# A change to a kernel

A Trainium2 kernel in raw Bass. Each change is traced through the code before it is run; then its result is given, and at the end why.

## The inputs

From the reference program:

~~~python
D_MODEL = 1024
BATCH = 1
SEQ = 1024
DEPTH = 1
DEC_BATCH = 8
DEC_SEQ = 8
PAST_LEN = 256
PAGE_SIZE = 128
D_MIX = D_MODEL
D_CONV = D_MIX // 2
CONV_W = 3
N_HEADS = 8
HEAD_DIM = (D_MIX - D_CONV) // N_HEADS
N_IDX_HEADS = 8
IDX_DIM = 64
TOPK_MAX = 256
Q_BLOCK = 128
ROPE_THETA = 10000.0
N_MEM = 256
MEM_HEADS = 4
MEM_HEAD_DIM = D_MODEL // MEM_HEADS
D_FF = 2816
EPS = 1e-6
ATTN_SCALE = HEAD_DIM ** -0.5
MEM_SCALE = MEM_HEAD_DIM ** -0.5
IDX_SCALE = (N_IDX_HEADS * IDX_DIM) ** -0.5
PROJ_SIZES = (D_CONV, D_CONV, D_CONV, N_HEADS * HEAD_DIM, N_HEADS * HEAD_DIM, N_HEADS * HEAD_DIM, N_IDX_HEADS * IDX_DIM, IDX_DIM, N_IDX_HEADS)
D_IN = 3 * D_CONV + 3 * N_HEADS * HEAD_DIM + N_IDX_HEADS * IDX_DIM + IDX_DIM + N_IDX_HEADS
kernel_name = 'hybrid_conv_dsa_memory_convffn_step'
~~~

The reference program's inputs, by name, type and shape:

~~~text
x_prompt: float32 [1, 1024, 1024]
x_sample: float32 [8, 8, 1024]
cache_k: float32 [1, 20, 128, 8, 64]
cache_v: float32 [1, 20, 128, 8, 64]
cache_idx_k: float32 [1, 20, 128, 64]
state_conv_mix: float32 [1, 8, 2, 512]
state_conv_ffn: float32 [1, 8, 2, 2816]
cache_mem_k: float32 [1, 8, 256, 4, 256]
cache_mem_v: float32 [1, 8, 256, 4, 256]
page_table: int32 [8, 2]
mem_prompt: float32 [1, 256, 1024]
g_mix: float32 [1, 1024]
w_in: float32 [1, 1024, 3656]
conv_mix_w: float32 [1, 3, 512]
q_norm_g: float32 [1, 64]
k_norm_g: float32 [1, 64]
w_out: float32 [1, 1024, 1024]
g_mem: float32 [1, 1024]
g_mem_src: float32 [1, 1024]
w_q_mem: float32 [1, 1024, 1024]
w_kv_mem: float32 [1, 1024, 2048]
mq_norm_g: float32 [1, 256]
mk_norm_g: float32 [1, 256]
w_o_mem: float32 [1, 1024, 1024]
g_ffn: float32 [1, 1024]
w_gu: float32 [1, 1024, 5632]
conv_ffn_w: float32 [1, 3, 2816]
conv_ffn_b: float32 [1, 2816]
w_down: float32 [1, 2816, 1024]
~~~

## The kernel

This version passes the check below. Parts that the changes do not touch are left out, as marked.

~~~python
from contextlib import ExitStack
import math
import numpy as np
import concourse.bass as bass
from concourse import mybir
F32 = mybir.dt.float32
F16 = mybir.dt.float16
BF16 = mybir.dt.bfloat16
I32 = mybir.dt.int32
I8 = mybir.dt.int8
ALU = mybir.AluOpType
ACT = mybir.ActivationFunctionType
AX = mybir.AxisListType
P = 128
D = 1024
KT = D // P
SEQ = 1024
DEC_B, DEC_T = 8, 8
NS = DEC_B * DEC_T
T = SEQ + NS
NT = 9
# ... lines 22 to 25 left out
H, HD = 8, 64
# ... lines 27 to 34 left out
FT = DFF // P
# ... lines 36 to 58 left out
def token_chunks():
# ... lines 60 to 75 stand in the diff
        on |= {"mk_rt": ("s2_rt", 2 * NT), "q7_rt": ("s2_rt", 2 * NT + 4), "q7_ss": ("mk_ss", 4)}
        for k in range(2):
            on |= {f"mkb_ld{k}": (f"kb_ld{k}", 128), f"mvb_ld{k}": (f"vb_ld{k}", 128),
# ... lines 79 to 85 stand in the diff
               "l8_ev": ("l6_ev", 2 * NT), "mkb_tp": ("kb_tp", 16), "mkb_ev": ("kb_ev", 16),
               "q7_tp": ("s2_tp", 4 * NT), "q7_te": ("s2_te", 4 * NT), "q7_raw": ("s2_raw", 4 * NT),
               "q7_n": ("s2_roped", 4 * NT), "ffnst_tp": ("mixst_tp", 1), "ffnst_ev": ("mixst_ev", 1)}
        for what, a in (("qk", 32), ("exp", 64), ("nm", 0), ("pv", 64)):
            on[f"ma_{what}"] = (f"at_{what}", a)
        on |= {"mk_lo": ("s2_lo", 34), "q7_lo": ("s2_lo", 38), "mkb_lo": ("sa_nm", DEC_B), "ma_plo": ("sa_p", DEC_B),
               "idx_ld": ("turns_ld", 32), "xp_ld": ("turns_ld", 32 + 32 * DEC_B * NPG), "h_moved": ("conv_lo", NC_T), "kb_lo": ("s3_acc", 48), "sa_plo": ("ws_ev", 1), "sv_hi": ("conv_t", 12), "sv_lo": ("conv_u", 4),
# ... lines 93 to 99 stand in the diff
                sems[name] = ctx.enter_context(nc.semaphore(name))
            return sems[name]
        def upto(name, count):
            return on.get(name, (name, 0))[1] + count
# ... lines 104 to 129 left out
        arena = sb("arena", [P, at // 4], F32)
        def view(region, shift, shape, dt=F32, parts=P):
            size = {F32: 4, I32: 4, F16: 2, BF16: 2, I8: 1}[dt]
            n = int(np.prod(shape))
            a = (off[region] + shift) // 4
            v = arena[0:parts, a:a + n * size // 4]
            if dt != F32:
                v = v.bitcast(dt)
            if len(shape) == 2:
                v = v.rearrange("p (a b) -> p a b", a=shape[0])
            if len(shape) == 3:
                v = v.rearrange("p (a b c) -> p a b c", a=shape[0], b=shape[1])
            return v
# ... lines 143 to 168 left out
        qi_ht = view("QK", ib + 8448, [DEC_B, NS])
# ... lines 170 to 197 left out
        memx = view("XM", 0, [2, D])
# ... lines 199 to 216 left out
        svp_hi = [view("QI", 1024 * k, [2, MD], F16) for k in range(DEC_B)]
        svp_lo = [view(r, 1024 * k, [2, MD], BF16) for r in ("KI", "SQ") for k in range(4)]
        ms_rows = view("W", 45056, [2 * NS])
        sp_hi, sp_lo = view("W", 47616, [2 * NS], F16), view("W", 47872, [2 * NS], BF16)
# ... lines 221 to 227 stand in the diff
        f21 = view("H", 6 * HB, [KH, 512])
        fs_hi, fs_lo = view("H", 8 * HB, [FT, NS], F16), view("H", 8 * HB + FT * NS * 2, [FT, NS], BF16)
# ... lines 230 to 233 left out
        s_hi, s_lo = token_sums(F16, 0), token_sums(BF16, 4 * 2 * TC * 2)
# ... lines 235 to 241 left out
        fw_hi = view("W", 32768, [7, 512], F16)
# ... lines 243 to 246 left out
        gs = gate_s[:, SB0:SB0 + DEC_B * STR].rearrange("p (b c) -> p b c", c=STR)
# ... lines 248 to 253 stand in the diff
        c_sum = view("XA", 164352, [4, 4, 512])
        cs_sum = view("XA", 197120, [2, 256])
        pieces = [view("XA", a, [512]) for a in (203776, 205824, 207872, 209920, 199168)] + \
            [mqkg[:, :, :].rearrange("p a b -> p (a b)"), turns[:, 0:16, :].rearrange("p a b -> p (a b)")]
        s3_part = gb[:, :].rearrange("p (a b) -> p a b", a=2)
# ... lines 259 to 261 left out
        class Weights:
# ... lines 263 to 272 left out
            def s(self, what):
                return sem(self.n(what))
            def load(self, e, n):
                src, width = self.chunks[n]
                for half in range(2):
                    if n >= 1:
                        e.wait_ge(sem(self.n("lo")), upto(self.n("lo"), 2 * (n - 1) + half + 1))
# ... lines 280 to 287 left out
            def split_hi(self, e, n, halves=(0, 1)):
# ... lines 289 to 292 left out
                before = self.used(n - 2) if n >= 2 else None
                if before:
                    e.wait_ge(sem(before[0]), upto(*before))
                for half in halves:
                    e.wait_ge(sem(self.n(f"ld{half}")), upto(self.n(f"ld{half}"), 16 * loads))
                    e.activation(self.high(n)[:, 4 * half:4 * half + 4, :], wst[half][:, :, 0:width],
                                 ACT.Copy).then_inc(self.s("hi"), 1)
            def split_lo(self, e, n, halves=(0, 1)):
                src, width = self.chunks[n]
                for half in halves:
                    e.wait_ge(sem(self.n("hi")), upto(self.n("hi"), 2 * n + half + 1))
# ... lines 304 to 306 left out
                    x.then_inc(self.s("lo"), 1)
            def ready(self, e, n):
                e.wait_ge(sem(self.n("lo")), upto(self.n("lo"), 2 * (n + 1)))
        w_in, w_out = io["w_in"][0], io["w_out"][0]
        w_kv, w_q, w_o = io["w_kv_mem"][0], io["w_q_mem"][0], io["w_o_mem"][0]
        w_gu, w_down = io["w_gu"][0], io["w_down"][0]
        A_QI, A_KI, A_V, A_CONV, A_Q, A_K = 0, 1, 2, 3, 7, 8
# ... lines 314 to 325 left out
        class Norm:
# ... lines 327 to 332 left out
            def s(self, what):
                return sem(self.n(what))
            def bank(self, j):
                return 6 if self.name == "nm" else 4 + 2 * (j % 2)
            def act_root(self, e, j):
# ... lines 338 to 340 left out
                if self.junk is None:
                    out = PS[0:n, b:b + 2, :].rearrange("p a b -> p (a b)")
                    if j >= 2:
                        e.wait_ge(sem(self.n("lo")), upto(self.n("lo"), j - 1))
                else:
                    out = self.junk[0:n, :]
                e.activation(out, self.src(j), ACT.Square,
                             accum_out=stat[0:n, j:j + 1]).then_inc(self.s("ss"), 1)
                e.wait_ge(sem(self.n("ss")), upto(self.n("ss"), j + 1))
                e.activation(stat[0:n, 16 + j:17 + j], stat[0:n, j:j + 1], ACT.Sqrt, bias=eps[0:n, :],
                             scale=1.0 / D).then_inc(self.s("rt"), 1)
            def dve_norm(self, e, j, out):
                n = self.tiles[j]
                e.wait_ge(sem(self.n("rt")), upto(self.n("rt"), j + 1))
                e.reciprocal(stat[0:n, 32 + j:33 + j], stat[0:n, 16 + j:17 + j]).then_inc(self.s("rc"), 1)
                e.wait_ge(sem(self.n("rc")), upto(self.n("rc"), j + 1))
                e.scalar_tensor_tensor(out(j), self.src(j), stat[0:n, 32 + j:33 + j], self.gain[0:n, :],
                                       ALU.mult, ALU.mult).then_inc(self.s("xn"), 1)
            def pe_turn(self, e, j, out):
# ... lines 360 to 362 left out
                if self.junk is not None and j >= 2:
                    e.wait_ge(sem(self.n("lo")), upto(self.n("lo"), j - 1))
# ... lines 365 to 367 left out
                t.then_inc(self.s("tp"), 1)
# ... lines 369 to 375 left out
            def act_hi(self, e, j):
                e.wait_ge(sem(self.n("tp")), upto(self.n("tp"), j + 1))
                t, hi, lo = self.parts(j)
                e.activation(hi, t, ACT.Copy).then_inc(self.s("hi"), 1)
            def dve_lo(self, e, j):
                e.wait_ge(sem(self.n("hi")), upto(self.n("hi"), j + 1))
                t, hi, lo = self.parts(j)
                e.tensor_tensor(lo, t, hi, ALU.subtract).then_inc(self.s("lo"), 1)
        tiles = [rows(j) for j in range(NT)]
        N1 = Norm("n1", tiles, lambda j: h[0:rows(j), j, :], xa_hi, xa_lo,
                  lambda e, j: e.wait_ge(sem(f"x_ld{x_group(j)}"), 16 if j < 3 else 48),
# ... lines 387 to 398 left out
        NI1 = 2 * NT
# ... lines 400 to 413 left out
        def value_done(m):
            return values_upto(m) // KT
# ... lines 416 to 478 left out
        NM = Norm("nm", [P, P], lambda j: memx[:, j, :], xm_hi, xm_lo,
                  lambda e, j: e.wait_ge(sem("memx_ld"), 32), gain=g_src)
# ... lines 481 to 486 left out
        rx_void = view("RX", 512, [5 * P], F16)
        rx_junk = [view("KI", shift, [(i + 1) * P], I8) for i, shift in zip(RADIX[RDVE:], (2496, 576, 1472))]
        tie = view("SQ", 0, [SEQ], F16)
        tie_rank = view("SQ", 2 * SEQ, [SEQ], F16)
        xnorm = view("QI", 0, [2, D])
# ... lines 492 to 497 stand in the diff
        LEFT = [(f11_hi, f11_lo), (x1_hi, x1_lo), (f12_hi, f12_lo), (f11_hi, f11_lo), (f22_hi, f22_lo), (x1_hi, x1_lo),
                (f11_hi, f11_lo)]
        LEFT_SUM = {P5: 0, P6: 1, P7: 2, P3: 3}
        CHAIN = (P1, P6, P7)
        BANKS = [(6, 7, 2, 3) if i in CHAIN else (4, 5, 0, 1) for i in range(7)]
        C11, C21, C12, C22 = range(4)
        ADDED = [(C11,), (C12, C22), (C11,), (C12,), (C21,), (C21, C22), (C12,)]
        SAMPLES = {P1: (0, (0, 1)), P5: (0, (1,)), P2: (KH, (0,)), P3: (KH, (1,))}
        DOWN = [(i, t) for i in range(6) for t in [0, 1, 2, 3] + [4] * (i in SAMPLES)] + [(P3, t) for t in (4, 0, 1, 2, 3)]
        def down_bank(i, t):
            return BANKS[i][t] if t < 4 else 5
        def bank_used(n):
# ... lines 510 to 529 stand in the diff
            if n >= 4:
                e.wait_ge(sem("mvs_lo"), upto("mvs_lo", n - 3))
# ... lines 532 to 534 left out
        def store_block(e, c, t0, t1):
            th, nh = c % 2, c // 2
            e.dma_start(io["o_yp"][0, th * 512 + t0 * P:th * 512 + t1 * P, nh * 512:(nh + 1) * 512]
                        .rearrange("(t p) d -> p t d", p=P), c_sum[:, c, t0:t1, :]).then_inc(sem("y_st"), 16)
        def store_samples(e, nh):
            for g in range(2):
                c0 = nh * 512 + g * 256
                e.dma_start(ys[:, c0:c0 + 256], cs_sum[g * NS:(g + 1) * NS, nh, :]).then_inc(sem("y_st"), 16)
        @block.sync
        def _(e):
            def const(dst, src):
                e.dma_start(dst, src).then_inc(sem("const"), 16)
            def first(dst, src):
                e.dma_start(dst, src).then_inc(sem("first"), 16)
            def turns(dst, src):
                e.dma_start(dst, src.rearrange("(j p) d -> p j d", p=P)).then_inc(sem("turns_ld"), 16)
            for j in range(NT):
                e.dma_start(h[0:rows(j), j, :], dram_rows([io["x_prompt"][0], xs], j)).then_inc(sem(f"x_ld{x_group(j)}"), 16)
# ... lines 553 to 590 left out
            store_roped(A_KI, range(NB - 1, NT))
# ... lines 592 to 602 stand in the diff
                for n in range(4 * j, 4 * j + 4) if j < 4 else ():
                    for twice in range(2):
# ... lines 605 to 612 stand in the diff
                e.dma_start(kpage[:, n % 2, :],
# ... lines 614 to 641 left out
            e.dma_start(io["o_cmp"][0, 0], mixst[16:18, :]).then_inc(sem("st_out"), 16)
            e.dma_start(io["o_cms"][0].rearrange("b t d -> (b t) d"), mixst[0:16, :]).then_inc(sem("st_out"), 16)
# ... lines 644 to 677 left out
            for j in range(NT):
                c0 = 512 if j else 0
                e.dma_start(h[0:rows(j), j, c0:D], dram_rows([io["x_prompt"][0], xs], j)[:, c0:D]
                            ).then_inc(sem(f"x2_ld{x_group(j)}"), 16)
# ... lines 682 to 720 left out
            for half in range(2):
                e.wait_ge(sem("fw_sum"), upto("fw_sum", 5 * FT))
                e.wait_ge(sem("fw_lo"), 7 * (FT - 1) + ((M5 if half == 0 else M7) + 1))
                ks = first_half(half)
                e.dma_start(dst[:, ks.start:ks.stop, :],
                            w_down[ks.start * P:ks.stop * P, 0:512].rearrange("(k p) n -> p k n", p=P)
# ... lines 727 to 747 stand in the diff
            e.wait_ge(sem("sw_ev"), item_end(P7) + 1)
            store_samples(e, 1)
            for t in range(4):
                e.wait_ge(sem("sw_ev"), item_end(P7) + 2 + t)
                store_block(e, C12, t, t + 1)
            e.wait_ge(sem("st_out"), 64)
# ... lines 754 to 791 left out
        def lin_samples(e, bank, x_hi, x_lo, wh, wl, ks, last=KT - 1):
# ... lines 793 to 805 left out
        def _(e):
            e.wait_ge(sem("first"), 16 * FIRSTS)
# ... lines 808 to 827 left out
            def project_item(L):
                c, j = ITEMS[L]
                w = A.chunks[c][1]
                if L == 0:
# ... lines 832 to 841 left out
                    mm.then_inc(sem("s2_mm"), 1)
# ... lines 843 to 851 left out
                mm.then_inc(sem("s2_mm"), 1)
            def value_step(j, k):
# ... lines 854 to 859 left out
                if j == NB:
                    mm = lin_samples(e, 4 + j % 4, lambda k: xa_hi[:, k, :], lambda k: xa_lo[:, k, :],
                                     A.high(A_V)[:, k:k + 1, :], A.low(A_V)[:, k:k + 1, :], [k])
                    if k == KT - 1:
                        mm.then_inc(sem("v_mm"), 1)
# ... lines 865 to 870 left out
                if k == KT - 1:
                    mm.then_inc(sem("v_mm"), 1)
            N1.pe_turn(e, 0, lambda j: h[0:rows(j), j, :])
            def turn_states():
# ... lines 875 to 879 left out
                t.then_inc(sem("st_tp"), 1)
# ... lines 881 to 923 left out
            e.wait_ge(sem("qi_ht"), 9)
# ... lines 925 to 1041 left out
                mm.then_inc(sem("sv_used"), 1)
# ... lines 1043 to 1058 left out
                        e.wait_ge(sem("q_ht"), 4)
# ... lines 1060 to 1351 left out
            def product(f, i, halves):
                for q in range(4):
                    k = slice(q * P, (q + 1) * P)
                    for w, s in ((fw_hi, s_hi), (fw_hi, s_lo), (fw_lo, s_hi)):
                        first, last = q == 0 and w is fw_hi and s is s_hi, q == 3 and w is fw_lo
# ... lines 1357 to 1368 left out
            for f in range(FT):
                for i in range(7):
                    if f == 0 and i in SUMMED:
                        e.wait_ge(sem("n3_clo"), upto("n3_clo", 20 + SUMMED.index(i) + 1))
# ... lines 1373 to 1388 left out
            def left_ready(i, k):
                if i == P1 and k == 0:
                    e.wait_ge(sem("f_lo"), KH)
# ... lines 1392 to 1394 left out
                if i in LEFT_SUM:
                    e.wait_ge(sem("as_lo"), upto("as_lo", KH * LEFT_SUM[i] + k + 1))
            def right_ready(i, k):
                if i == P1 and k == 0:
# ... lines 1399 to 1406 stand in the diff
                for k in range(KH):
                    if first:
                        left_ready(i, k)
                        right_ready(i, k)
                    e.matmul(out, xh[:, k, cols], wh[:, k, :], start=(k == 0 and i not in (P6, P7)), stop=False,
# ... lines 1412 to 1415 left out
                mm.then_inc(sem("sw_mm"), 1)
            def down_samples(i, first):
# ... lines 1418 to 1426 left out
                mm.then_inc(sem("sw_mm"), 1)
# ... lines 1428 to 1432 left out
            for n, (i, t) in enumerate(DOWN):
# ... lines 1434 to 1437 left out
                if (i, t) == (P1, 4):
                    e.wait_ge(sem("ffnst_ev"), upto("ffnst_ev", 2))
                if bank_used(n):
                    e.wait_ge(sem("sw_ev"), bank_used(n))
# ... lines 1442 to 1447 left out
                    e.wait_ge(sem("f_st"), FT)
# ... lines 1449 to 1451 left out
                if (i, t) == (P1, 3):
                    e.wait_ge(sem("ffnst_ev"), upto("ffnst_ev", 1))
                    turn_ffn_states(16, FT)
        @block.scalar
        def _(e):
            def copy(out, in_, name, **kw):
                e.activation(out, in_, ACT.Copy, **kw).then_inc(sem(name), 1)
# ... lines 1459 to 1478 left out
            def item_square(L):
                n = rows(ITEMS[L][1])
                e.wait_ge(sem("s2_mm"), L + 1)
# ... lines 1482 to 1499 left out
            steps = [0]
            def sign_step():
                if steps[0] == BITS:
                    return
                e.wait_ge(sem("rx_cand"), steps[0] + 1)
# ... lines 1505 to 1514 left out
            for L in range(NI1 + 2):
                if L < NI1:
# ... lines 1517 to 1524 left out
                    e.wait_ge(sem("s2_mm"), L + 1)
# ... lines 1526 to 1537 left out
            e.wait_ge(sem("st_tp"), 1)
            copy(mix_sw[:, :, :].rearrange("p a b -> p (a b)"), PS[:, 6, 0:NC_T * 20], "st_ev")
            copy(ffn_sw[:, :, :].rearrange("p a b -> p (a b)"), PS[:, 7, 0:FT * 20], "st_ev")
            def value_out(j):
                n = rows(j)
                e.wait_ge(sem("v_mm"), j + 1)
                if j >= 2:
                    e.wait_ge(sem(f"v_st{j % 2}"), 16 * (j // 2))
                    e.wait_ge(sem("v_lo"), j - 1)
                for to, name in ((v_f32[0:n, j % 2, :], "v_f32"), (v_hi[0:n, j, :], "v_ev")):
# ... lines 1548 to 1556 stand in the diff
                if m >= 2:
                    e.wait_ge(sem("s3_acc"), m - 1)
# ... lines 1559 to 1561 left out
            for j in range(value_done(ND - 2), NT):
                value_out(j)
            copy(kiTb[:, :, PAST:S_KEYS], kiT_s[:, :].rearrange("p (b c) -> p b c", c=DEC_T), "ik_ev")
            for half in range(2):
                e.wait_ge(sem("ik_tp"), half + 1)
# ... lines 1567 to 1574 stand in the diff
                if t == 0 and g == 0:
                    if f >= 1:
                        e.wait_ge(sem("conv_lo"), f)
                e.wait_ge(sem("s4_mm"), x + 1)
                copy((cb_s, cc_s, ch_s)[g][:, t0:t0 + tn], PS[:, x % 8, 0:tn], "s4_ev")
                if t == 0 and g == 0:
# ... lines 1581 to 1586 stand in the diff
                    for tap, out in enumerate((cc_s, ch_s, tap2)):
# ... lines 1588 to 1599 left out
            for L in range(NI1 + 2, NI + TURN_LAG):
# ... lines 1601 to 1604 left out
                if L == NI1 + NT + 2:
                    e.wait_ge(sem("s2_mm"), NI1 + NT)
# ... lines 1607 to 1643 left out
            def value_hi(b):
                for pg in range(NPG):
                    e.wait_ge(sem(f"vb_ld{pg}"), 16 * (b + 1))
                    if b >= 2:
                        e.wait_ge(sem("sv_used"), b - 1)
                    copy(vs_hi[:, b % 2, pg, :], vpage[:, pg, :], "sv_hi")
            memory_out(0)
            for b in range(DEC_B + 1):
# ... lines 1652 to 1657 left out
                if b == 0:
                    e.wait_ge(sem("s2_mm"), NI)
                    B.split_hi(e, 1)
                    e.wait_ge(sem("st_out"), 32)
# ... lines 1662 to 1676 left out
                if b >= 1:
                    q = b - 1
                    e.wait_ge(sem("sa_tt"), q + 1)
                    if q >= 2:
                        e.wait_ge(sem("sv_used"), q - 1)
# ... lines 1682 to 1687 left out
            e.wait_ge(sem("sv_used"), DEC_B)
# ... lines 1689 to 1830 left out
            def weight_hi(f, i):
# ... lines 1832 to 1835 left out
                else:
                    e.wait_ge(sem("fw_sum"), upto("fw_sum", 5 * f + WSUMMED.index(i) + 1))
# ... lines 1838 to 1854 left out
            def token_singles(g):
                b11, b12, b21, b22 = turned(g)
# ... lines 1857 to 1882 left out
            def down_hi(half):
                e.wait_ge(sem(f"dw_ld{half}"), upto(f"dw_ld{half}", 16))
                ks = first_half(half)
# ... lines 1886 to 1926 left out
            def left_hi(n):
                a, k = STEPS[n]
                to = f11_hi if a % 2 else x1_hi
                e.wait_ge(sem("as_sum"), upto("as_sum", n + 1))
                if k == 0 and a >= 1:
# ... lines 1932 to 1946 stand in the diff
                e.dma_start(c_sum[:, c, :, :], h3[th * 512:(th + 1) * 512, nh * 512:(nh + 1) * 512]
                            .rearrange("(t p) d -> p t d", p=P)).then_inc(sem(f"rs_ld{nh}"), 16)
            for w in range(6):
                for k in range(KH):
                    if w == 0 and k == 2:
                        e.wait_ge(sem("f_lo"), FT - 1)
                        e.wait_ge(sem("f_lo_last"), upto("f_lo_last", 1))
                        e.wait_ge(sem("f_st"), FT)
                        residual_block(C11)
                        residual_block(C21)
                        for nh in range(2):
                            for g in range(2):
                                c0 = nh * 512 + g * 256
                                e.dma_start(cs_sum[g * NS:(g + 1) * NS, nh, :], h3[SEQ:T, c0:c0 + 256]
                                            ).then_inc(sem("rs_ld0"), 16)
                    if w == 0 and k == 6:
# ... lines 1963 to 1966 left out
                        x.then_inc(sem("ffnst_ev"), 1)
                    if w == 1 and k == 3:
                        e.wait_ge(sem("st_out"), 64)
                        residual_block(C12)
                        residual_block(C22)
# ... lines 1972 to 1978 stand in the diff
        @block.vector
        def _(e):
# ... lines 1981 to 1984 left out
            e.wait_ge(sem("first"), 16 * FIRSTS)
# ... lines 1986 to 2059 left out
            def item_lo(L):
# ... lines 2061 to 2065 left out
                if j == NB:
                    hi, lo = {A_Q: (qs_hi, qs_lo), A_K: (ks_hi, ks_lo)}[c]
                    e.tensor_tensor(lo[:, :, :], bank[:, :, 0:NS], hi[:, :, :], ALU.subtract).then_inc(sem("s2_lo"), 1)
                elif c in (A_Q, A_K):
                    hi, lo = {A_Q: (q_hi, q_lo), A_K: (k_hi, k_lo)}[c]
# ... lines 2071 to 2096 left out
            e.wait_ge(sem("selc"), 48)
# ... lines 2098 to 2243 left out
                        e.wait_ge(sem("s2_mm"), NI)
# ... lines 2245 to 2303 left out
            e.wait_ge(sem("st_out"), 32)
# ... lines 2305 to 2453 left out
            def token_sum(g, first, end):
                b11, b12, b21, b22 = turned(g)
# ... lines 2456 to 2526 left out
                    e.wait_ge(sem("f_st"), f)
# ... lines 2528 to 2560 left out
            def left_sum(n):
                a, k = STEPS[n]
                s = f21[:, k, :]
                if n == 0:
                    e.wait_ge(sem("f_lo"), FT - 1)
                    e.wait_ge(sem("f_lo_last"), upto("f_lo_last", 1))
# ... lines 2567 to 2572 stand in the diff
                if a == 2:
                    t = s3_part[:, k % 2, :]
                    e.wait_ge(sem("as_lo"), upto("as_lo", n - 1))
                    link(e.tensor_tensor(t, f22_hi[:, k, :], s, ALU.subtract))
                    e.tensor_tensor(t, t, f22_lo[:, k, :], ALU.add).then_inc(sem("as_sum"), 1)
# ... lines 2578 to 2593 stand in the diff
                e.wait_ge(sem("rs_ld0"), upto("rs_ld0", 16 * 6))
                if i >= P5:
                    e.wait_ge(sem("rs_ld1"), upto("rs_ld1", 32))
                if t < 4:
                    for c in ADDED[i]:
                        x = e.tensor_tensor(c_sum[:, c, t, :], PS[:, down_bank(i, t), :], c_sum[:, c, t, :], ALU.add)
                else:
                    for c in SAMPLES[i][1]:
                        x = e.tensor_tensor(cs_sum[:, c, :], PS[:, down_bank(i, t), 0:256], cs_sum[:, c, :], ALU.add)
                x.then_inc(sem("sw_ev"), 1)
# ... lines 2604 to 2622 stand in the diff
        def _(e):
# ... lines 2624 to 2639 left out
            e.memset(qi_ht[:, :, :], 0.0).then_inc(sem("qi_ht"), 1)
            e.wait_ge(sem("qi_ht"), 1)
            by_head(lambda hh: qi_ht, qiT_s, "qi_ht")
            e.wait_ge(sem("qi_ht"), H + 1)
# ... lines 2644 to 2647 left out
                return v[:, SB0:SB0 + DEC_B * STR].rearrange("p (b c) -> p b c", c=STR)[:, :, 0:DEC_T]
# ... lines 2649 to 2654 stand in the diff
                e.wait_ge(sem("v_ev"), j + 1)
                e.tensor_tensor(v_lo[0:n, j, :], v_f32[0:n, j % 2, :], v_hi[0:n, j, :], ALU.subtract
# ... lines 2657 to 2664 stand in the diff
                e.tensor_copy(us[:, :, 0:2], mix_sw[:, f, 0:16].rearrange("p (b c) -> p b c", c=2))
# ... lines 2666 to 2709 left out
            for odd in range(2):
                for out, src in ((qm_hi, qs_hi), (qm_lo, qs_lo)):
                    e.tensor_copy(masked_blocks(out, odd), src[odd * HD:(odd + 1) * HD, :, :].rearrange(
                        "p a (b c) -> p a b c", c=DEC_T)).then_inc(sem("q_ht"), 1)
            e.wait_ge(sem("q_ht"), 4)
# ... lines 2715 to 2770 left out
            for f in range(FT):
# ... lines 2772 to 2783 left out
                e.tensor_copy(g_state[:, f, 16:18], gate_s[:, SEQ:SEQ + 2]).then_inc(sem("f_st"), 1)
                weight_lo(f + 1, M7)
# ... lines 2786 to 2811 stand in the diff
          "g_ffn", "w_gu", "conv_ffn_w", "conv_ffn_b", "w_down"]
OUTPUTS = [("o_yp", (1, SEQ, D)), ("o_ys", (DEC_B, DEC_T, D)), ("o_kp", (1, 1, SEQ, H, HD)),
           ("o_vp", (1, 1, SEQ, H, HD)), ("o_ikp", (1, 1, SEQ, HD)), ("o_cmp", (1, 1, 2, DC)),
           ("o_cfp", (1, 1, 2, DFF)), ("o_mk", (1, 1, NMEM, MH, MD)), ("o_mv", (1, 1, NMEM, MH, MD)),
           ("o_ks", (1, DEC_B, DEC_T, H, HD)), ("o_vs", (1, DEC_B, DEC_T, H, HD)), ("o_iks", (1, DEC_B, DEC_T, HD)),
           ("o_cms", (1, DEC_B, 2, DC)), ("o_cfs", (1, DEC_B, 2, DFF))]
# ... lines 2818 to 2837 left out
def kernel(**inputs):
# ... lines 2839 to 2843 left out
    io = {name: nc.dram_tensor(name, a.shape, mybir.dt.from_np(a.dtype), kind="ExternalInput").ap()
          for name, a in arrays.items()}
    for name, shape in OUTPUTS:
        io[name] = nc.dram_tensor(name, shape, F32, kind="ExternalOutput").ap()
# ... lines 2848 to 2850 left out
~~~

## The check

Each version is built for the chip and then run in the instruction-level simulator with its race detector on. The run must end, and the outputs must be finite and agree with the reference within bounds. A version can fail by a data race, a semaphore race, a deadlock, NaN or inf, wrong values, a read of memory that it has not written, or a refusal by the build. The simulator fills memory that was never written with NaN and refuses most reads of bytes that still belong to an earlier tile.

## Change 1, to the kernel above

~~~diff
--- before.py
+++ after.py
@@ -60,16 +60,20 @@
     return [(0, 512), (512, 512), (1024, NS)]
 def x_group(j):
     return j if j < 3 else 2 + j // 3
+KH = FT // 2
 def topk_cols(i):
     return sum((k + 1) * P for k in range(2, i))
 def build(nc, io):
     ctx = ExitStack()
     with ctx:
         sems = {}
-        on = {}
+        on = {"tw_sum": ("n1_ss", NT), "tw_hi": ("n1_rt", NT), "tw_lo": ("n1_rc", NT), "tw_st": ("n1_tp", NT),
+              "tw_ld0": ("x_ld0", 16), "tw_ld1": ("x_ld1", 16)}
+        between = {"ss": 4 * KH, "rt": 4 * KH, "rc": 4 * KH, "tp": 32 * KH}
         for what in ("ss", "rt", "rc", "xn", "tp", "hi", "lo"):
-            on |= {f"nm_{what}": (f"n1_{what}", NT), f"n2_{what}": (f"n1_{what}", NT + 2),
-                   f"n3_{what}": (f"n1_{what}", 2 * NT + 2)}
+            b = NT + between.get(what, 0)
+            on |= {f"nm_{what}": (f"n1_{what}", b), f"n2_{what}": (f"n1_{what}", b + 2),
+                   f"n3_{what}": (f"n1_{what}", b + NT + 2)}
         on |= {"qm_zero": ("n1_xn", NT + 2), "n2_xn": ("n1_xn", NT + 3), "n3_xn": ("n1_xn", 2 * NT + 3)}
         for what, a, b in (("hi", 18, 34), ("lo", 18, 34), ("ld0", 272, 400), ("ld1", 272, 400)):
             on |= {f"wb_{what}": (f"wa_{what}", a), f"wc_{what}": (f"wa_{what}", b)}
@@ -79,7 +83,7 @@
                    f"dw_ld{k}": (f"vb_ld{k}", 256)}
         on |= {"f_t": ("s4_ev", 36), "n3_chi": ("s3_relu", 48), "n3_cs": ("s2_ss", 18), "fw_sum": ("topk", 7),
                "as_sum": ("sd_mm", DEC_B), "as_hi": ("sd_sum", DEC_B), "as_lo": ("sa_tt", DEC_B),
-               "ws_sum": ("sv_used", DEC_B), "ws_hi": ("v_mm", NT), "ws_lo": ("q_ht", 4), "ws_part": ("qi_ht", H + 1),
+               "tz_ld": ("sv_used", DEC_B), "ws_hi": ("v_mm", NT), "ws_lo": ("q_ht", 4),
                "rs_ld0": ("selc", 48), "rs_ld1": ("sel_ld", 16), "f_c22": ("rx_cand", 33), "n3_clo": ("v_lo", 9), "f_r": ("at_max", 64), "f_part": ("at_n", NB),
                "fw_ps": ("conv_hi", 6), "f_lo_last": ("dw_lo_first", 1)}
         on |= {"dw_hi": ("fw_hi", 7 * FT), "dw_lo": ("fw_lo", 7 * FT), "l8_mm": ("l6_mm", 2 * NT),
@@ -93,7 +97,7 @@
                "mvs_hi": ("sa_exp", DEC_B), "mvs_lo": ("conv_u", 20), "ms_raw": ("sa_pte", 2 * DEC_B),
                "ms_rt": ("sa_qk", DEC_B), "s2_gn": ("w_relu", DEC_B), "ms_plo": ("w_relu", DEC_B + 2 * NT), "mv_hi": ("conv_hi", NC_T)}
         for k in range(5):
-            on[f"x2_ld{k}"] = (f"x_ld{k}", 16 if k < 3 else 48)
+            on[f"x2_ld{k}"] = (f"x_ld{k}", 16 + 32 * len(range(k, KH, 2)) if k < 2 else 16 if k < 3 else 48)
         def sem(name):
             name = on.get(name, (name, 0))[0]
             if name not in sems:
@@ -221,7 +225,7 @@
         mp_s = view("W", 48128, [NMEM], parts=NS)
         st_mix = view("QK", 0, [DC], parts=20)
         st_ffn = view("QK", 2048, [DFF], parts=20)
-        KH, HB = FT // 2, FT // 2 * 512 * 2
+        HB = KH * 512 * 2
         f11_hi, f11_lo = view("H", 0, [KH, 512], F16), view("H", HB, [KH, 512], BF16)
         f12_hi, f12_lo = view("H", 2 * HB, [KH, 512], F16), view("H", 3 * HB, [KH, 512], BF16)
         f22_hi, f22_lo = view("H", 4 * HB, [KH, 512], F16), view("H", 5 * HB, [KH, 512], BF16)
@@ -248,6 +252,8 @@
         conv_own = conv_s[:, SB0:SB0 + DEC_B * STR].rearrange("p (b c) -> p b c", c=STR)[:, :, 0:DEC_T]
         combos, plain = view("QI", 8192, [5, 4, P]), view("KI", 1024, [2, 4, P])
         dst = view("W", 2304, [KH, 512])
+        tw_in = [view("QK", 8192 * b, [2, 2, 512]) for b in range(2)]
+        tw_hi, tw_lo = view("XM", 0, [4, 512], F16), view("XM", 4096, [4, 512], BF16)
         z_hi = [view("XA", 0, [KH, 512], F16), view("XA", 141824, [KH, 512], F16)]
         z_lo = [view("XA", HB, [KH, 512], BF16), view("XA", 141824 + HB, [KH, 512], BF16)]
         x1_hi, x1_lo = view("XA", 2 * HB, [KH, 512], F16), view("XA", 130560, [KH, 512], BF16)
@@ -492,6 +498,8 @@
         xnorm2 = view("XA", KT * T * 2 + NC_T * T * 2, [2, D])
         mixst = view("KI", 1024, [DC], parts=18)
         ffnst = view("XA", 164352 + 16384, [DFF], parts=18)
+        tw_dram = [nc.dram_tensor("tw_hi_scratch", [4, P, KH, 512], F16, kind="Internal").ap(),
+                   nc.dram_tensor("tw_lo_scratch", [4, P, KH, 512], BF16, kind="Internal").ap()]
         h3 = nc.dram_tensor("h3_scratch", [T, D], F32, kind="Internal").ap()
         FIRSTS, CONSTS = 2, 13
         P1, P5, P2, P6, P4, P7, P3 = range(7)
@@ -510,20 +518,19 @@
             return max([m + 1 for m in range(n) if down_bank(*DOWN[m]) == down_bank(*DOWN[n])] or [0])
         def item_end(i):
             return max(n + 1 for n, it in enumerate(DOWN) if it[0] == i)
-        W_BLOCKS = {P5: ((0, 1), (0, 0)), P2: ((1, 0),), P6: ((1, 1),), P4: ((1, 0),), P7: ((1, 1), (0, 1)), P3: ((1, 1),)}
-        PIECES = [(i, k, kh, nh) for i in range(1, 7) for k in range(KH) for kh, nh in W_BLOCKS[i]]
+        PIECES = [(i, k) for i in (P2, P3) for k in range(KH)]
+        W_BLOCK = {P2: (1, 0), P3: (1, 1)}
         NPIECE = len(pieces)
-        def piece(i, k, n=0):
-            return pieces[PIECES.index((i, k, *W_BLOCKS[i][n])) % NPIECE]
-        def piece_loaded(e, i, k, n=0):
-            x = PIECES.index((i, k, *W_BLOCKS[i][n]))
+        T_ORDER = [P5, P6, P4, P7]
+        T_AT = (0, 1, 3, 2)
+        TW = {P5: 0, P7: 1, P6: 2, P4: 3}
+        def piece(i, k):
+            return pieces[PIECES.index((i, k)) % NPIECE]
+        def piece_loaded(e, i, k):
+            x = PIECES.index((i, k))
             e.wait_ge(sem(f"ws_ld{x % NPIECE}"), 16 * (x // NPIECE + 1))
-        def right(i, k):
-            return KH * (i - 1) + k + 1
         STEPS = [(a, k) for a in range(4) for k in range(KH)]
         STEP_ENDS = [0, 11, 17, 22, 28, 37, 44, 44]
-        def sum_count(i, k):
-            return KH * (P5, P6, P4, P7).index(i) + k + 1
         def first_half(half):
             return range(6) if half == 0 else range(6, KH)
         def memory_value_page(e, n):
@@ -592,11 +599,23 @@
             A.load(e, 3)
             e.wait_ge(sem("const"), 16 * CONSTS)
             pages = [e.value_load(pts[0:1, n:n + 1], min_val=0, max_val=N_POOL - 1) for n in range(DEC_B * NPG)]
+            def sum_load(k):
+                if k >= 2:
+                    e.wait_ge(sem("tw_lo"), upto("tw_lo", 4 * (k - 1)))
+                for kh in range(2):
+                    e.dma_start(tw_in[k % 2][:, kh, :, :].rearrange("p a b -> p (a b)"),
+                                w_down[(kh * KH + k) * P:(kh * KH + k + 1) * P, :]).then_inc(sem(f"tw_ld{k % 2}"), 16)
+            def sum_store(k):
+                e.wait_ge(sem("tw_lo"), upto("tw_lo", 4 * (k + 1)))
+                for to, x in zip(tw_dram, (tw_hi, tw_lo)):
+                    e.dma_start(to[:, :, k, :].rearrange("i p n -> p i n"), x[:, :, :]).then_inc(sem("tw_st"), 16)
+            e.wait_ge(sem("st_tp"), 1)
+            e.wait_ge(sem("n1_ss"), NT)
+            sum_load(0)
+            sum_load(1)
             e.wait_ge(sem("s2_tp"), NI1)
             for k in range(3):
                 e.wait_ge(sem(f"s2_st{k}"), 16 * len([m for m in STORED if m % 3 == k and m < NI1]))
-            for j in range(2):
-                e.dma_start(memx[:, j, :], io["mem_prompt"][0, j * P:(j + 1) * P, :]).then_inc(sem("memx_ld"), 16)
             for j in range(NT):
                 e.wait_ge(sem("v_f32"), j + 1)
                 e.dma_start(dram_rows(new_v, j), v_f32[0:rows(j), j % 2, :]).then_inc(sem(f"v_st{j % 2}"), 16)
@@ -605,8 +624,18 @@
                         e.dma_start(idx_raw[:, n, twice * HD:(twice + 1) * HD],
                                     io["cache_idx_k"][0][bass.ds(pages[n], 1)].rearrange("a p d -> (a p) d")
                                     ).then_inc(sem("idx_ld"), 16)
-            for n in range(4, 9):
+                if j in (2, 4, 6, 8):
+                    sum_store(j // 2 - 1)
+                    sum_load(j // 2 + 1)
+            for n, ks in zip(range(4, 9), ((4, 5), (6, 7), (8,), (9,), (10,))):
                 A.load(e, n)
+                for k in ks:
+                    sum_store(k)
+                    if k + 2 < KH:
+                        sum_load(k + 2)
+            e.wait_ge(sem("tw_st"), upto("tw_st", 32 * KH))
+            for j in range(2):
+                e.dma_start(memx[:, j, :], io["mem_prompt"][0, j * P:(j + 1) * P, :]).then_inc(sem("memx_ld"), 16)
             def key_page(n):
                 if n >= 2:
                     e.wait_ge(sem("kb_tp"), n - 1)
@@ -727,21 +756,35 @@
                             ).then_inc(sem(f"dw_ld{half}"), 16)
             e.wait_ge(sem("gu_mm"), 7 * FT)
             e.wait_ge(sem("fw_lo"), 7 * FT)
-            for x, (i, k, kh, nh) in enumerate(PIECES):
-                if k == 0 and (kh, nh) == W_BLOCKS[i][0]:
-                    if i == P2:
-                        e.wait_ge(sem("ffnst_ev"), upto("ffnst_ev", 2))
-                        e.dma_start(io["o_cfp"][0, 0], ffnst[16:18, :]).then_inc(sem("st_out"), 16)
-                        e.dma_start(io["o_cfs"][0].rearrange("b t d -> (b t) d"), ffnst[0:16, :]).then_inc(sem("st_out"), 16)
-                    if i == P7:
-                        e.wait_ge(sem("sw_ev"), item_end(P2))
-                        store_block(e, C11, 0, 4)
-                        store_samples(e, 0)
-                if x >= NPIECE:
-                    before = PIECES[x - NPIECE]
-                    e.wait_ge(sem("ws_lo"), upto("ws_lo", right(before[0], before[1])))
-                e.dma_start(pieces[x % NPIECE], w_down[(kh * KH + k) * P:(kh * KH + k + 1) * P, nh * 512:(nh + 1) * 512]
-                            ).then_inc(sem(f"ws_ld{x % NPIECE}"), 16)
+            e.wait_ge(sem("tw_st"), upto("tw_st", 32 * KH))
+            def sums_load(i):
+                for z, x in zip((z_hi, z_lo), tw_dram):
+                    e.dma_start(z[i % 2][:, :, :], x[TW[i]]).then_inc(sem("tz_ld"), 16)
+            def pieces_load(i, ks):
+                for k in ks:
+                    x = PIECES.index((i, k))
+                    if x >= NPIECE:
+                        e.wait_ge(sem("ws_lo"), upto("ws_lo", x - NPIECE + 1))
+                    (kh, nh) = W_BLOCK[i]
+                    e.dma_start(pieces[x % NPIECE], w_down[(kh * KH + k) * P:(kh * KH + k + 1) * P, nh * 512:(nh + 1) * 512]
+                                ).then_inc(sem(f"ws_ld{x % NPIECE}"), 16)
+            e.wait_ge(sem("dw_lo_first"), 1)
+            e.wait_ge(sem("dw_lo"), upto("dw_lo", 1))
+            sums_load(P5)
+            pieces_load(P2, range(KH))
+            e.wait_ge(sem("ffnst_ev"), upto("ffnst_ev", 2))
+            e.dma_start(io["o_cfp"][0, 0], ffnst[16:18, :]).then_inc(sem("st_out"), 16)
+            e.dma_start(io["o_cfs"][0].rearrange("b t d -> (b t) d"), ffnst[0:16, :]).then_inc(sem("st_out"), 16)
+            e.wait_ge(sem("sw_mm"), item_end(P5))
+            sums_load(P6)
+            e.wait_ge(sem("sw_mm"), item_end(P2))
+            sums_load(P4)
+            e.wait_ge(sem("sw_ev"), item_end(P2))
+            store_block(e, C11, 0, 4)
+            store_samples(e, 0)
+            e.wait_ge(sem("sw_mm"), item_end(P6))
+            sums_load(P7)
+            pieces_load(P3, range(KH))
             e.wait_ge(sem("sw_ev"), item_end(P7))
             store_block(e, C21, 0, 4)
             store_block(e, C22, 0, 4)
@@ -1399,8 +1442,10 @@
                     e.wait_ge(sem("dw_lo_first"), 1)
                 if i == P1 and k == 6:
                     e.wait_ge(sem("dw_lo"), upto("dw_lo", 1))
-                if i != P1:
-                    e.wait_ge(sem("ws_lo"), upto("ws_lo", right(i, k)))
+                if i in W_BLOCK:
+                    e.wait_ge(sem("ws_lo"), upto("ws_lo", PIECES.index((i, k)) + 1))
+                if i in T_ORDER and k == 0:
+                    e.wait_ge(sem("tz_ld"), upto("tz_ld", 32 * (T_ORDER.index(i) + 1)))
             def down_tile(i, t, first):
                 (xh, xl), wh, wl, cols = LEFT[i], z_hi[i % 2], z_lo[i % 2], slice(t * P, (t + 1) * P)
                 out = PS[:, down_bank(i, t), :]
@@ -1548,9 +1593,21 @@
                     for out, cs in tile_parts(j, 4 + j % 4):
                         x = e.activation(to[:, cs], out, ACT.Copy)
                     x.then_inc(sem(name), 1)
+            def sum_hi(k):
+                if k == 0:
+                    e.wait_ge(sem("s2_mm"), NI1)
+                else:
+                    e.wait_ge(sem("tw_st"), upto("tw_st", 32 * k))
+                for q in range(4):
+                    e.wait_ge(sem("tw_sum"), upto("tw_sum", 4 * k + q + 1))
+                    copy(tw_hi[:, q, :], tw_in[k % 2][:, T_AT[q] // 2, T_AT[q] % 2, :], "tw_hi")
+            SUM_HI_AT = {4: 7, 7: 8, 9 + 5: 9, 18 + 5: 10}
             for m in range(ND):
                 for j in range(value_done(m - 2), value_done(m - 1)):
                     value_out(j)
+                for j in range(value_done(m - 5), value_done(m - 4)):
+                    if j % 2:
+                        sum_hi(j // 2)
                 if m == 8:
                     A.split_hi(e, A_CONV)
                 e.wait_ge(sem("s3_mm"), m + 1)
@@ -1567,8 +1624,11 @@
                 copy(kiTb[:, 4 * half:4 * half + 4, 0:PAST],
                      PS[:, 4 + 2 * half:6 + 2 * half, :].rearrange("p a (b c) -> p (a b) c", c=PAST), "ik_ev")
             e.wait_ge(sem("ik_ev"), 3)
+            sum_hi(4)
             sign_step()
+            sum_hi(5)
             sign_step()
+            sum_hi(6)
             for x, item in enumerate(L4):
                 f, t, g = item
                 t0, tn = token_chunks()[t]
@@ -1581,6 +1641,8 @@
                     A.split_hi(e, A_CONV + f + 1)
                 if (t, g) in ((0, 2), (1, 1)):
                     sign_step()
+                if x in SUM_HI_AT:
+                    sum_hi(SUM_HI_AT[x])
                 if t == 2 and g == 2:
                     sign_step()
                     e.wait_ge(sem("conv_u"), f + 1)
@@ -1932,15 +1994,9 @@
                     e.wait_ge(sem("sw_mm"), item_end((P1, P5, P6)[a - 1]))
                 copy(to[:, k, :], s3_part[:, k % 2, :] if a == 2 else f21[:, k, :], "as_hi")
             def right_hi(i, k):
-                if i in (P2, P3):
-                    piece_loaded(e, i, k)
-                else:
-                    e.wait_ge(sem("ws_sum"), upto("ws_sum", sum_count(i, k)))
-                if k == 0 and i >= 2:
+                piece_loaded(e, i, k)
+                if k == 0:
                     e.wait_ge(sem("sw_mm"), item_end(i - 2))
-                if k == 0 and i == P5:
-                    e.wait_ge(sem("dw_lo_first"), 1)
-                    e.wait_ge(sem("dw_lo"), upto("dw_lo", 1))
                 copy(z_hi[i % 2][:, k, :], piece(i, k), "ws_hi")
             def residual_block(c):
                 th, nh = c % 2, c // 2
@@ -1972,7 +2028,8 @@
                     first, steps = STEP_ENDS[w], STEP_ENDS[w + 1] - STEP_ENDS[w]
                     for n in range(first + steps * k // KH, first + steps * (k + 1) // KH):
                         left_hi(n)
-                    right_hi(w + 1, k)
+                    if w + 1 in W_BLOCK:
+                        right_hi(w + 1, k)
                 if w == 0:
                     e.wait_ge(sem("ffnst_tp"), upto("ffnst_tp", 2))
                     copy(ffnst[:, 2048:DFF], PS[0:18, 4:6, :].rearrange("p a b -> p (a b)")[:, 0:DFF - 2048], "ffnst_ev")
@@ -2567,6 +2624,8 @@
                 if a == 0:
                     link(e.tensor_tensor(s, s, f22_hi[:, k, :], ALU.add))
                     e.tensor_tensor(s, s, f22_lo[:, k, :], ALU.add).then_inc(sem("as_sum"), 1)
+                if a in (1, 3):
+                    e.wait_ge(sem("as_lo"), upto("as_lo", n - (KH if a == 1 else 2 * KH) + 1))
                 if a == 1:
                     link(e.tensor_tensor(s, s, f11_hi[:, k, :], ALU.subtract))
                     e.tensor_tensor(s, s, f11_lo[:, k, :], ALU.subtract).then_inc(sem("as_sum"), 1)
@@ -2578,16 +2637,6 @@
                 if a == 3:
                     link(e.tensor_tensor(s, f12_hi[:, k, :], s, ALU.subtract))
                     e.tensor_tensor(s, s, f12_lo[:, k, :], ALU.add).then_inc(sem("as_sum"), 1)
-            def left_lo(n):
-                a, k = STEPS[n]
-                hi, lo = (f11_hi, f11_lo) if a % 2 else (x1_hi, x1_lo)
-                e.wait_ge(sem("as_hi"), upto("as_hi", n + 1))
-                e.tensor_tensor(lo[:, k, :], s3_part[:, k % 2, :] if a == 2 else f21[:, k, :], hi[:, k, :], ALU.subtract
-                                ).then_inc(sem("as_lo"), 1)
-            def right_part(i, k):
-                piece_loaded(e, i, k)
-                e.wait_ge(sem("ws_lo"), upto("ws_lo", right((P5, P6)[i == P4], k)))
-                e.tensor_tensor(piece(i, k), piece(i, k), z_hi[1][:, k, :], ALU.subtract).then_inc(sem("ws_part"), 1)
             def down_sum(i, t):
                 n = DOWN.index((i, t))
                 e.wait_ge(sem("sw_mm"), n + 1)
@@ -2604,19 +2653,12 @@
             for w in range(6):
                 first, steps = STEP_ENDS[w], STEP_ENDS[w + 1] - STEP_ENDS[w]
                 for k in range(KH):
-                    if w + 1 in (P6, P4):
-                        right_part(w + 1, k)
                     for n in range(first + steps * k // KH, first + steps * (k + 1) // KH):
                         left_sum(n)
-                        if n > first or w in (2, 4):
-                            left_lo(n - 1)
-                    if k in (4, 7, 9):
+                    if w > 0 and k in (4, 7, 9):
                         down_sum(w, (4, 7, 9).index(k))
-                if w in (0, 2, 4, 5):
-                    left_lo(STEP_ENDS[w + 1] - 1)
-                down_sum(w, 3)
-                if w in SAMPLES:
-                    down_sum(w, 4)
+                for t in range(0 if w == 0 else 3, 5 if w in SAMPLES else 4):
+                    down_sum(w, t)
             for t in (4, 0, 1, 2, 3):
                 down_sum(P3, t)
         @block.gpsimd
@@ -2649,6 +2691,19 @@
             us = u_s[:, SB0:SB0 + DEC_B * STR].rearrange("p (b c) -> p b c", c=STR)
             def sample(v):
                 return v[:, SEQ:T].rearrange("p (b c) -> p b c", c=DEC_T)
+            def sums_of(k):
+                v = tw_in[k % 2]
+                b11, b12, b21, b22 = v[:, 0, 0, :], v[:, 0, 1, :], v[:, 1, 0, :], v[:, 1, 1, :]
+                e.wait_ge(sem(f"tw_ld{k % 2}"), upto(f"tw_ld{k % 2}", 32 * (k // 2 + 1)))
+                for q, (out, a, b) in enumerate(((b11, b12, b11), (b12, b22, b12), (b22, b22, b11), (b21, b21, b22))):
+                    if q:
+                        e.wait_ge(sem("tw_sum"), upto("tw_sum", 4 * k + q))
+                    e.tensor_tensor(out, a, b, ALU.subtract).then_inc(sem("tw_sum"), 1)
+            def lows_of(k):
+                for q in range(4):
+                    e.wait_ge(sem("tw_hi"), upto("tw_hi", 4 * k + q + 1))
+                    e.tensor_tensor(tw_lo[:, q, :], tw_in[k % 2][:, T_AT[q] // 2, T_AT[q] % 2, :], tw_hi[:, q, :],
+                                    ALU.subtract).then_inc(sem("tw_lo"), 1)
             last_of = {f: max(x for x, it in enumerate(L4) if it[0] == f) for f in range(NC_T)}
             for j in range(NT):
                 n = rows(j)
@@ -2657,8 +2712,21 @@
                                 ).then_inc(sem("v_lo"), 1)
                 if j in (3, 5):
                     A.split_lo(e, A_CONV, [int(j == 5)])
+                if j % 2 == 0:
+                    sums_of(j // 2)
+                else:
+                    lows_of(j // 2)
+            lows_of(4)
+            for k in (5, 6):
+                sums_of(k)
+                if k < 6:
+                    lows_of(k)
             for f in range(NC_T):
                 A.split_lo(e, A_CONV + f + 1)
+                for k in ((6, 7), (8,), (9,), (10,))[f]:
+                    lows_of(k)
+                    if k + 1 < KH:
+                        sums_of(k + 1)
                 e.wait_ge(sem("s4_ev"), last_of[f] + 1)
                 if f == 0:
                     e.memset(u_s[:, 0:2], 0.0)
@@ -2786,26 +2854,24 @@
                 weight_lo(f + 1, M6)
                 weight_lo(f + 1, M2)
             down_lo(e, 1, "dw_lo")
-            def right_sum(i, k):
-                v = piece(i, k)
-                if i in (P5, P7):
-                    piece_loaded(e, i, k, 0)
-                    piece_loaded(e, i, k, 1)
-                    e.tensor_tensor(v, v, piece(i, k, 1), ALU.subtract).then_inc(sem("ws_sum"), 1)
-                if i in (P6, P4):
-                    e.wait_ge(sem("ws_part"), upto("ws_part", KH * (i == P4) + k + 1))
-                    e.tensor_tensor(v, v, z_lo[1][:, k, :], ALU.subtract).then_inc(sem("ws_sum"), 1)
+            def left_lo(n):
+                a, k = STEPS[n]
+                hi, lo = (f11_hi, f11_lo) if a % 2 else (x1_hi, x1_lo)
+                e.wait_ge(sem("as_hi"), upto("as_hi", n + 1))
+                e.tensor_tensor(lo[:, k, :], s3_part[:, k % 2, :] if a == 2 else f21[:, k, :], hi[:, k, :], ALU.subtract
+                                ).then_inc(sem("as_lo"), 1)
             def right_lo(i, k):
-                e.wait_ge(sem("ws_hi"), upto("ws_hi", right(i, k)))
+                x = PIECES.index((i, k))
+                e.wait_ge(sem("ws_hi"), upto("ws_hi", x + 1))
                 e.tensor_tensor(z_lo[i % 2][:, k, :], piece(i, k), z_hi[i % 2][:, k, :], ALU.subtract
                                 ).then_inc(sem("ws_lo"), 1)
-            for i in range(1, 7):
+            for w in range(6):
+                first, steps = STEP_ENDS[w], STEP_ENDS[w + 1] - STEP_ENDS[w]
                 for k in range(KH):
-                    if i not in (P2, P3):
-                        right_sum(i, k)
-                    if k >= 1:
-                        right_lo(i, k - 1)
-                right_lo(i, KH - 1)
+                    for n in range(first + steps * k // KH, first + steps * (k + 1) // KH):
+                        left_lo(n)
+                    if w + 1 in W_BLOCK:
+                        right_lo(w + 1, k)
 INPUTS = ["x_prompt", "x_sample", "cache_k", "cache_v", "cache_idx_k", "state_conv_mix", "state_conv_ffn",
           "cache_mem_k", "cache_mem_v", "page_table", "mem_prompt", "g_mix", "w_in", "conv_mix_w", "q_norm_g",
           "k_norm_g", "w_out", "g_mem", "g_mem_src", "w_q_mem", "w_kv_mem", "mq_norm_g", "mk_norm_g", "w_o_mem",
~~~

### Trace

1. Hunks in order.
 - Semaphore map: `tw_*` placed on `n1_*` and `x_ld0/1`, bases shifted by `between`; `tz_ld` on `sv_used`; `ws_sum` and `ws_part` dropped; `x2_ld0/1` rebased.
 - Views `tw_in` (QK, 2 x 8192 B) and `tw_hi`/`tw_lo` (XM 0..8191); DRAM scratch `tw_dram`.
 - `PIECES` cut to P2 and P3; `T_ORDER`, `T_AT`, `TW` added; `right` and `sum_count` dropped.
 - Sync, early: `sum_load`/`sum_store` in the value loop and beside `A.load`; `memx` load moved after them.
 - Sync, late: `sums_load`, `pieces_load`, and the ffn state stores moved.
 - PE: `right_ready` waits `tz_ld` or `ws_lo`.
 - ACT: `sum_hi` calls; `right_hi` only for P2 and P3.
 - DVE: `left_lo` and `right_part` removed, new `as_lo` waits, `down_sum` rescheduled.
 - GpSimd: `sums_of`, `lows_of`, `left_lo`; `right_sum` dropped, `right_lo` only for P2 and P3.

2. Are the bases right? KH = 11. `tw_st` adds 11 stores x 2 DMAs x 16 = 352, so `nm_tp` starts at 361. `tw_ld0` serves k = 0,2,..,10: 16 + 6 x 32 = 208. `tw_ld1`: 16 + 5 x 32 = 176. `x2_ld` agrees. NM cannot increment early, because `memx` is loaded only after `upto("tw_st", 32 * KH)`. This closes.

3. Is the algebra the old one? `sums_of` leaves b12-b11, b22-b12, b22-(b12-b11), and b21 minus that. `T_AT = (0, 1, 3, 2)` reads b11, b12, b22, b21. `TW` maps P5, P7, P6, P4 to 0..3. The old P5, P7, P6 and P4 formulas are identical. The in-place chain is held by `tw_sum` waits between the instructions. Closed.

4. Slots. `sum_load(k)` waits `tw_lo` 4(k-1), which means the lows of k-2 are done. `sum_hi(k)` waits `tw_st` 32k before overwriting `tw_hi`. Store k cannot yet be in flight, since it needs `lows_of(k)`. Closed. The start of `tw_in` waits `st_tp`, after which `st_mix` and `st_ffn` in QK are free. Its overlap with `qi_ht` depends on `ib`, which is left out. `tw_hi` starts after `s2_mm` NI1, whereas the old `memx` load into the same XM bytes followed the `s2_st` waits; what else XM holds is left out, so this stays open.

5. Can the early pipeline stall? Middle trip, k = 6: ACT `sum_hi(6)` needs `tw_st` 192, so store 5, issued in the n = 4 trip. It also needs `sums_of(6)`, whose load follows store 4. Trip n = 5 calls `A.load(e, 5)` first, which needs `split_lo` of chunk 4; GpSimd does that at f = 0, before `lows_of(6)`. Last trip: `sum_hi(10)` at x = 23 needs store 9 (n = 7), and `A.load(e, 7)` needs chunk 6 lows, produced at f = 2 before `lows_of(9)`. No cycle appears in the printed lines. Whether `value_done(ND - 5)` reaches 8 rests on unprinted `values_upto`.

6. `left_lo` on GpSimd. DVE overwrites `f21[k]` for a = 1 after `as_lo` n-11+1, and for a = 3 after n-22+1, exactly GpSimd's last read of that k. `s3_part` alternates under `as_lo` n-1. ACT and GpSimd use the same step order, and operands are SBUF. Closed.

7. `tz_ld`: P6 is loaded after `item_end(P5)` and P4 after `item_end(P2)`, on one semaphore, while PE waits +64 for P6. Can P4's increments help meet +64 while P6 is still landing? No printed wait confirms P6's arrival before `sums_load(P4)`. The Trainium skill's DMA page says that two DMAs in flight on one semaphore can satisfy the earlier count early. P4 against P7 has the same shape. This is a possible semaphore race, late in the kernel.

8. Late sync order, now traced with numbers. `pieces` has 5 + 2 = 7 entries, so `NPIECE` = 7. `pieces_load(P2, range(KH))` covers x = 0..10. For x >= 7 it runs `e.wait_ge(sem("ws_lo"), upto("ws_lo", x - NPIECE + 1))`: x = 7 needs 1, x = 8 needs 2, x = 9 needs 3, x = 10 needs 4. Only afterwards come the wait on `ffnst_ev` and the two DMAs of `o_cfp` and `o_cfs` that increment `st_out`.

9. Who supplies the fourth `ws_lo`? GpSimd `right_lo(P2, 3)` waits `ws_hi` x+1 = 4. That comes from ACT `right_hi(P2, 3)`, called at w = 1, k = 3. The k-body order in ACT is `if w == 1 and k == 3:` `e.wait_ge(sem("st_out"), 64)`, the two `residual_block` calls, then `left_hi`, then `if w + 1 in W_BLOCK: right_hi(w + 1, k)`. So ACT reaches the `st_out` wait having done `right_hi(P2, 0..2)` only.

10. Could `st_out` reach 64 otherwise? `o_cmp` and `o_cms` give 32, matching the waits on 32 elsewhere. The ffn state stores give the other 32, matching the final sync wait for 64. In the new sync order these two sit behind piece x = 10. Could `ws_lo` be met by older increments? Its base is `q_ht` 4, and the four `q_ht` increments of the masked copies are that base; the wait is for 8. The third `right_lo` brings it to 7. The old code avoided this by issuing the ffn stores when i == P2 and k == 0, ahead of every P2 piece.

11. The circle: sync waits `ws_lo` +4; GpSimd waits `ws_hi` +4; ACT waits `st_out` 64; `st_out` waits for sync to issue the two stores. Timing cannot break it, since each queue executes its waits in program order. Earlier pieces do not help: x = 9 needs 3 and gets it, and x = 10 stops.

12. Ranking: the circle of step 11 is certain on every schedule. The `tz_ld` overlap between P6 and P4 is only possible and lies after it, because sync never reaches `sums_load(P6)`. The XM question is unproven, with its lines left out. The forecast is a hang during the w = 1 stage of the down projection.

Verdict before the run: it deadlocks (chance of passing: 4 in 100).

### Result

The version failed with a data race.

~~~text
RaceCondition: Single-core race (core 0)
WRITE(arena) without proper synchronization with prior op READ(arena) which is Pool instruction #757, but this WRITE is only synchronized with Pool instructions through #754. The current op is SDMA packets on HWDGE queue of Activation (qActDynamicHW) engines 0,1,2,3,4,5,6,7,8,9,10,11,12,13,14,15 (#28 on engine 0).
Prior Instruction I-23659 :  PL TensorTensor out=[dt.bfloat16@arena_set+9728:[[106784, 128], [1, 512]]] in=[dt.float32@arena_set+41088:[[53392, 128], [1, 512]], dt.float16@arena_set+4096:[[106784, 128], [1, 512]]] op=AluOpType.subtract 
Current Instruction I-18247 : ACT DMACopy wait:S[f_st]>=22 out=[dt.float32@arena_set+41088:[[53392, 128], [512, 4], [1, 512]]] in=[dt.float32@h3_scratch_set:[[1024, 128], [131072, 4], [1, 512]]] queue=qActDynamicHW mode=Copy oob_is_err=True cce_op=AluOpType.bypass single_packet=False ant_dge_precooked=True  update:S[selc]+=16
~~~

## Trying a fix

The Activation-queue DMA writes `c_sum` block C11 at float 41088, byte 164352. Pool #757 still reads that byte while writing bf16 at 9728, byte 19456 = HB + 8 * 1024: `z_lo[0]`, k = 8, the second-half low of `dst`. `dst` rows 8 to 10 lie under C11. The deleted `dw_lo` wait in `right_hi(P5, 0)` had ordered ACT behind them; `f_st` 22 reaches only Pool #754. ACT must wait `dw_lo` again, best immediately before `residual_block(C11)`. Two printed ordering faults follow. Steps 8 to 11: piece 10 holds back the stores that `st_out` 64 needs, so they go after the seven unwaited pieces. Step 7: increments for P4 and P7 are ordered after neither the preceding PE wait nor its counted increments, so `sums_load` must confirm the earlier load.

~~~diff
--- before.py
+++ after.py
@@ -759,4 +759,5 @@
             e.wait_ge(sem("tw_st"), upto("tw_st", 32 * KH))
             def sums_load(i):
+                e.wait_ge(sem("tz_ld"), upto("tz_ld", 32 * T_ORDER.index(i)))
                 for z, x in zip((z_hi, z_lo), tw_dram):
                     e.dma_start(z[i % 2][:, :, :], x[TW[i]]).then_inc(sem("tz_ld"), 16)
@@ -772,8 +773,9 @@
             e.wait_ge(sem("dw_lo"), upto("dw_lo", 1))
             sums_load(P5)
-            pieces_load(P2, range(KH))
+            pieces_load(P2, range(NPIECE))
             e.wait_ge(sem("ffnst_ev"), upto("ffnst_ev", 2))
             e.dma_start(io["o_cfp"][0, 0], ffnst[16:18, :]).then_inc(sem("st_out"), 16)
             e.dma_start(io["o_cfs"][0].rearrange("b t d -> (b t) d"), ffnst[0:16, :]).then_inc(sem("st_out"), 16)
+            pieces_load(P2, range(NPIECE, KH))
             e.wait_ge(sem("sw_mm"), item_end(P5))
             sums_load(P6)
@@ -2009,4 +2011,5 @@
                         e.wait_ge(sem("f_lo_last"), upto("f_lo_last", 1))
                         e.wait_ge(sem("f_st"), FT)
+                        e.wait_ge(sem("dw_lo"), upto("dw_lo", 1))
                         residual_block(C11)
                         residual_block(C21)
~~~

The `dw_lo` wait puts C11 behind the second-half lows, whose ACT highs come earlier in program order. The stores need only `ffnst_ev` 2, reached without any P2 piece, so the circle opens. Waits of 0, 32, 64 and 96 above the `tz_ld` base order each load's increments. None waits on later work. The remaining risk is `sums_load(P5)`: its bytes may have another late reader in left-out lines. No space or total count changes, so passing is likelier than not. Chance of passing: 73 in 100.

The patched version passed the check.

The run confirms the patched version, though not on a chip. It cures the race. The piece split and the `tz_ld` waits were not tested alone, so the run does not show that either was needed. Given up is overlap between the `tz_ld` loads for P6 and P4 and between those for P4 and P7; the last four P2 pieces now wait on `ffnst_ev`. The added P5 and P6 waits are redundant.

## Why change 1 failed

The deciding rule is on the Trainium skill's architecture page: engines run in parallel and are ordered only by semaphores. Before the change, the wait in `right_hi(P5, 0)` at k = 0 protected the residual DMA at k = 2 through ACT's program order. Sync's wait on `dw_lo` does not hold ACT's queue. A chip could therefore overwrite `w_down` data before Pool reads it (not run).

The trace in hindsight. No numbered step visited the failing place. Step 1 reduced the hunk to "`right_hi` only for P2 and P3" and never listed the waits deleted with it, nor asked what else they ordered.

Step 12 was wrong to rank the circle first: the race sits at w = 0, the circle at w = 1, k = 3.

Steps 8 to 11 still hold as code reading, so the hang was probably next (not run).

Step 7 was right to doubt `tz_ld`, but step 12 left it "only possible". By the printed waits, P4's increments are ordered neither after the PE wait for P6 nor after the increments that it counts, and P7's stand the same way to the wait for P4.

To carry over. When a change removes or moves waits, directly or with a helper call that contained them, list everything later on that same engine, DMAs issued from its queue included, and any work on other engines that waits for it, that those waits also ordered, and check each against the waits that remain. An equal wait added on another engine's queue does not by itself replace them.
